# A change to a kernel

A Trainium2 kernel in raw Bass. Each change is traced through the code before it is run; then its result is given, and at the end why.

## The inputs

From the reference program:

~~~python
D_MODEL = 1024
BATCH = 1
SEQ = 256
DEPTH = 1
GRID_W = 64
CTX_LEN = 256
MIX_W = D_MODEL
POOL_W = MIX_W // 2
SSM_W = MIX_W - POOL_W
POOL_WINDOWS = (2, 4, 8, 16)
POOL_GROUPS = len(POOL_WINDOWS)
POOL_GW = POOL_W // POOL_GROUPS
SSM_GROUP = 16
SSM_GROUPS = SSM_W // SSM_GROUP
SSM_STATE = 64
N_EXPERTS = 32
N_EXPERT_GROUPS = 4
EXPERTS_PER_GROUP = N_EXPERTS // N_EXPERT_GROUPS
TOP_K = 2
D_EXPERT = D_MODEL // 2
ROUTE_BLOCK = 128
EPS = 1e-6
DT_MIN = 0.001
DT_MAX = 0.1
N_MOD = 6
kernel_name = "hybrid_pool_s5_moe_prefix_dit"
_drawn_inputs = setup_inputs
def setup_inputs(seed: int = 0) -> dict:
    key = jax.random.key(seed)
    ks = jax.random.split(key, 32)
    nrm = lambda k, shape, s: jax.random.normal(k, shape, jnp.float32) * s
    D = D_MODEL
    G, P, I = SSM_GROUPS, SSM_STATE, SSM_GROUP
    a_im_init = jnp.broadcast_to(math.pi * jnp.arange(P, dtype=jnp.float32), (DEPTH, 2, G, P))
    return {
        "x": nrm(ks[0], (BATCH, SEQ, D), 1.0),
        "c": nrm(ks[1], (BATCH, D), 1.0),
        "ctx": nrm(ks[2], (BATCH, CTX_LEN, D), 1.0),
        "c_ctx": nrm(ks[3], (D,), 1.0),
        "w_mod": nrm(ks[4], (DEPTH, D, N_MOD * D), 0.5 * D ** -0.5),
        "b_mod": nrm(ks[5], (DEPTH, N_MOD * D), 0.02),
        "g_mix": 1.0 + nrm(ks[6], (DEPTH, D), 0.02),
        "g_ffn": 1.0 + nrm(ks[7], (DEPTH, D), 0.02),
        "w_in": nrm(ks[8], (DEPTH, D, MIX_W), D ** -0.5),
        "w_out": nrm(ks[9], (DEPTH, MIX_W, D), MIX_W ** -0.5),
        "w_pool": nrm(ks[10], (DEPTH, POOL_GROUPS, POOL_GW, POOL_GW), POOL_GW ** -0.5),
        "s_pool": 1.0 + nrm(ks[11], (DEPTH, POOL_W), 0.02),
        "ssm_a_re": -0.5 + nrm(ks[12], (DEPTH, 2, G, P), 0.01),
        "ssm_a_im": a_im_init + nrm(ks[13], (DEPTH, 2, G, P), 0.01),
        "ssm_log_dt": jax.random.uniform(ks[14], (DEPTH, 2, G), jnp.float32, math.log(DT_MIN), math.log(DT_MAX)),
        "ssm_b_re": nrm(ks[15], (DEPTH, 2, G, P, I), (2 * I) ** -0.5),
        "ssm_b_im": nrm(ks[16], (DEPTH, 2, G, P, I), (2 * I) ** -0.5),
        "ssm_c_re": nrm(ks[17], (DEPTH, 2, G, I, P), (2 * P) ** -0.5),
        "ssm_c_im": nrm(ks[18], (DEPTH, 2, G, I, P), (2 * P) ** -0.5),
        "ssm_d": nrm(ks[19], (DEPTH, SSM_W), 1.0),
        "w_glu": nrm(ks[20], (DEPTH, SSM_W, SSM_W), SSM_W ** -0.5),
        "b_glu": nrm(ks[21], (DEPTH, SSM_W), 0.02),
        "w_router": nrm(ks[22], (D, N_EXPERTS), D ** -0.5),
        "b_router": nrm(ks[23], (N_EXPERTS,), 0.01),
        "w_gate": nrm(ks[24], (DEPTH, N_EXPERTS, D, D_EXPERT), D ** -0.5),
        "w_up": nrm(ks[25], (DEPTH, N_EXPERTS, D, D_EXPERT), D ** -0.5),
        "w_down": nrm(ks[26], (DEPTH, N_EXPERTS, D_EXPERT, D), D_EXPERT ** -0.5),
        "g_final": 1.0 + nrm(ks[27], (D,), 0.02),
    }
def setup_inputs(seed=0):
    import zlib
    import numpy as np
    out = dict(_drawn_inputs(seed))
    spreads = {}
    factors = {'ctx': 47.864,
     'c_ctx': 29.344,
     'g_mix': 3.061,
     's_pool': 3.651,
     'ssm_a_re': 62.56,
     'ssm_a_im': 19.977,
     'ssm_log_dt': 27.597,
     'ssm_b_re': 24.272,
     'ssm_b_im': 29.68,
     'ssm_c_re': 58.885,
     'ssm_c_im': 23.416,
     'b_glu': 46.817,
     'g_final': 9.646,
     'g_ffn': 4.044}
    for name, (base, spread) in spreads.items():
        noise = np.random.default_rng([zlib.crc32(name.encode()), seed]).standard_normal(out[name].shape)
        drawn = base * np.exp(spread * noise) if base else spread * noise
        out[name] = __import__('jax').numpy.asarray(drawn.astype(out[name].dtype))
    for name, factor in factors.items():
        out[name] = (out[name] * factor).astype(out[name].dtype)
    return out
~~~

## The kernel

This version passes the check below. Parts that the changes do not touch are left out, as marked.

~~~python
import itertools
import math
from contextlib import ExitStack
import numpy as np
import concourse.bass as bass
from concourse import mybir
ALU = mybir.AluOpType
ACT = mybir.ActivationFunctionType
AX = mybir.AxisListType
F32 = mybir.dt.float32
I32 = mybir.dt.int32
P = 128
# ... lines 13 to 16 left out
SLOTS = 32
BIG = 65536.0
HUGE = 1e30
# ... lines 20 to 25 left out
C_ID, C_UP, C_ONE, C_IOTA, C_STACK, C_COLS = 0, 128, 256, 384, 512, 544
# ... lines 27 to 40 left out
        row, at = t // GRID, t % GRID
# ... lines 42 to 45 left out
def hybrid_block(nc, x, ctx, w_mod, columns, ssm_bc, b_mod_rows, w_in, w_out, w_pool, w_glu, w_router, b_router,
                 w_gate, w_up, w_down, g_final, consts, pool_consts, out):
    D = x.shape[2]
    KD = D // P
    T = x.shape[1]
    NT = T // P
    NE = w_router.shape[1]
    NGRP = 4
    EPG = NE // NGRP
# ... lines 55 to 61 left out
    with ExitStack() as stack:
# ... lines 63 to 65 left out
        def S(name):
            if name not in sems:
                sems[name] = stack.enter_context(nc.semaphore(name))
            return sems[name]
# ... lines 70 to 86 left out
        ms2, rstd2, ms3 = small[:, 12:16], small[:, 16:20], small[:, 20:24]
        ps = stack.enter_context(nc.psum_tensor("ps", [P, 8, 512], F32))
        ident = cst[:, C_ID:C_ID + P]
        upper = cst[:, C_UP:C_UP + P]
        ones = cst[:, C_ONE:C_ONE + P]
        iota = cst[:, C_IOTA:C_IOTA + 4 * SLOTS]
        stack4 = cst[:, C_STACK:C_STACK + NE]
# ... lines 94 to 104 left out
        wo_pool = wts[:, 8192:12288].rearrange("p (k n) -> p k n", k=4)
        wo_ssm = wts[:, 20480:24576].rearrange("p (k n) -> p k n", k=4)
        wglu = wts[:, 16384:18432].rearrange("p (k n) -> p k n", k=4)
        cat = wts[:, 18432:20480].rearrange("p (k t) -> p k t", k=KD)
# ... lines 109 to 124 left out
        modrow = mr[:, :].rearrange("p (r n) -> p r n", r=3)
# ... lines 126 to 130 left out
        wrt = wr[:, 0:KD * NE].rearrange("p (k e) -> p k e", k=KD)
        acc = cb[:, 0:2048]
# ... lines 133 to 142 left out
        x2 = rc[:, 6144:8192].rearrange("p (t d) -> p t d", t=NT)
        xn2 = ra[:, 0:2048].rearrange("p (t d) -> p t d", t=NT)
        h2P = ra[:, 0:2048].rearrange("p (t k q) -> p t k q", t=NT, k=KD)
        hn = [ra[:, 5120:6144], rc[:, 3072:4096]]
        g1x = [ra[:, 5120:6144], rc[:, 2048:3072]]
        xaT = ra[:, 2048:4096].rearrange("p (t k q) -> p t k q", t=NT, k=KD)
# ... lines 149 to 156 left out
        rt = cb[:, 2048:4096]
        NCOL = 4 * NE + 4
# ... lines 159 to 169 left out
        brb = rt[:, 0:NE]
        sc = rt[:, 32:96].rearrange("p (t e) -> p t e", t=NT)
        sel = rt[:, 96:160].rearrange("p (t e) -> p t e", t=NT)
        one1 = rt[:, 160:224].rearrange("p (t e) -> p t e", t=NT)
        one2 = rt[:, 224:288].rearrange("p (t e) -> p t e", t=NT)
        msk = rt[:, 288:352].rearrange("p (t e) -> p t e", t=NT)
        gw = rt[:, 352:416].rearrange("p (t e) -> p t e", t=NT)
        top8 = rt[:, 416:480].rearrange("p (t g n) -> p t g n", t=NT, g=NGRP)
        gs = rt[:, 480:488].rearrange("p (t g) -> p t g", t=NT)
        gm = rt[:, 488:496].rearrange("p (t g) -> p t g", t=NT)
        rank = rt[:, 496:528]
# ... lines 181 to 186 stand in the diff
        ctmp = wr[:, KD * NE:].rearrange("p (k e) -> p k e", k=KD)
        Wg = [wts[:, 12288 * b:12288 * b + 4096].rearrange("p (k f) -> p k f", k=KD) for b in range(2)]
        Wu = [wts[:, 12288 * b + 4096:12288 * b + 8192].rearrange("p (k f) -> p k f", k=KD) for b in range(2)]
        early = [r2[:, :].rearrange("p (k f) -> p k f", k=KD // 2), cb[:, 0:2048].rearrange("p (k f) -> p k f", k=KD // 2)]
# ... lines 191 to 199 left out
        def gu_load(eng, b, e, half, which="gate up"):
            at = slice(4 * F * half, 4 * F * half + 4 * F)
            for name, dst, src in (("gate", Wg, w_gate), ("up", Wu, w_up)):
                if name in which:
                    eng.dma_start(dst[b].rearrange("p k f -> p (k f)")[:, at],
                                  src[0, e].rearrange("(p k) f -> p (k f)", k=KD)[:, at]).then_inc(S(f"gu_in{b}{half}"), 16)
# ... lines 206 to 208 left out
        def down_load(eng, four, half, which=range(4)):
            at = slice(2 * D * half, 2 * D * half + 2 * D)
            for j in which:
                eng.dma_start(Wd[j].rearrange("p k d -> p (k d)")[:, at],
                              w_down[0, four(j)].rearrange("(p k) d -> p (k d)", k=FC)[:, at]).then_inc(S(f"down_in{half}"), 16)
        def down_load_one(eng, four, f, which, done, c0=slice(0, 1024)):
            for j in which:
                eng.dma_start(Wd[j][:, f, c0], w_down[0, four(j)].rearrange("(p k) d -> p k d", k=FC)[:, f, c0]).then_inc(S(done), 16)
# ... lines 217 to 225 left out
        def _(sp):
            sp.dma_start(vt[:, :], columns).then_inc(S("vec_in"), 16)
            sp.dma_start(modrow[0:97:32], b_mod_rows.rearrange("j (r n) -> j r n", r=3)).then_inc(S("bmod_in"), 16)
# ... lines 229 to 246 left out
            def last_third(j, gate):
                cols = slice(2048 * 2 + D * gate, 2048 * 2 + D * gate + D)
                sp.dma_start(wm2[j].rearrange("p (a n) -> p a n", a=2),
                             w_mod[0, 2 * j * P:2 * (j + 1) * P, cols].rearrange("(a p) n -> p a n", a=2)).then_inc(S(f"wblock_in{j}"), 16)
# ... lines 251 to 253 left out
            sp.dma_start(wo_ssm, w_out[0].rearrange("(k p) n -> p k n", p=P)[:, 4:8, :]).then_inc(S("wo_ssm_in"), 16)
# ... lines 255 to 267 left out
            sp.dma_start(wo_pool, w_out_v[:, 0:4, :]).then_inc(S("wo_pool_in"), 16)
# ... lines 269 to 275 left out
            sp.dma_start(gffb, row_dram[1:2, 0:D].broadcast_to([P, D])).then_inc(S("gff_in"), 16)
# ... lines 277 to 279 left out
            sp.dma_start(ra[:, 6144:8192], row_dram[0:1].broadcast_to([P, 2048])).then_inc(S("g1_in"), 16)
            sp.dma_start(sh2c, row_dram[0, D:2 * D].rearrange("(p k) -> p k", k=KD)).then_inc(S("sh2c_in"), 16)
            sp.wait_ge(S("pool_mm"), 2)
            gu_load(sp, 0, 0, 0, "up")
            for j in range(4):
                sp.wait_ge(S("mod2_used"), 2 * j + 2)
                last_third(j, 1)
            sp.wait_ge(S("y_mm"), 1)
            for t in range(NT):
                sp.dma_start(x2[:, t, :], x[0, t * P:(t + 1) * P]).then_inc(S("xres_in"), 16)
            gu_load(sp, 0, 0, 1, "up")
            sp.wait_ge(S("hp_ready"), 1)
            for half in range(2):
                gu_load(sp, 1, 1, half, "gate")
# ... lines 294 to 296 left out
            sp.wait_ge(S("mix_pool"), 1)
            for half in range(2):
                down_load(sp, lambda j: j, half, (0,))
            sp.wait_ge(S("mod2_used"), KD + 6)
# ... lines 301 to 318 stand in the diff
                    for half in range(2):
                        sp.wait_ge(S("gu_half"), 8 * i + 2 * b + half + 1)
                        gu_load(sp, b, (4 * i + 2 + b) % NE, half)
            def downs(i, half):
                sp.wait_ge(S("down_mm" if half else "down_half"), 4 * i if half else i)
                down_load(sp, lambda j: (4 * i + j) % NE, half)
            def next_two(i):
                for b in range(2):
                    for half in range(2):
                        sp.wait_ge(S("gu_half"), 8 * i + 4 + 2 * b + half + 1)
                        gu_load(sp, b, (4 * i + 4 + b) % NE, half)
# ... lines 330 to 333 left out
            for half in range(2):
                sp.wait_ge(S("gu_half"), 3 + half)
                gu_load(sp, 1, 3, half)
            sp.wait_ge(S("gu_half"), 6)
            gu_load(sp, 0, 4, 1)
            for half in range(2):
                sp.wait_ge(S("gu_half"), 7 + half)
                gu_load(sp, 1, 5, half)
# ... lines 342 to 346 left out
            last_four = sp.value_load(pairs[0:1, 0:1], min_val=NE // 4 - 1, max_val=NE - 1)
# ... lines 348 to 352 left out
            def last_down(j):
                return (4 * last_four + j) % NE
# ... lines 355 to 361 left out
            for h in range(2):
                down_load_one(sp, last_down, 3, range(4), f"down_last{h}", slice(512 * h, 512 * h + 512))
# ... lines 364 to 370 left out
        def _(gp):
            gp.memset(cb[:, 2048:4096], 0.0).then_inc(S("cb_zero"), 1)
            gp.wait_ge(S("consts_set"), 2)
            for t in range(4):
                gp.wait_ge(S("ss_ready"), t + 1)
                gp.tensor_scalar(ms[:, t:t + 1], ms[:, t:t + 1], 1.0 / D, EPS, ALU.mult, ALU.add).then_inc(S("ms_ready"), 1)
# ... lines 377 to 379 left out
            def step(ins):
                steps[0] += 1
                ins.then_inc(S("pw_step"), 1)
# ... lines 383 to 387 left out
            for rr, h in ((0, 1), (1, 0), (1, 1)):
                g = slice(8 * h, 8 * h + 8)
                pr = LPv[:, 1, 0, g, 0:L].unsqueeze(3).broadcast_to([P, 8, L, SG])
                pi = LPv[:, 1, 1, g, 0:L].unsqueeze(3).broadcast_to([P, 8, L, SG])
                br_ = Br[:, 1, 0, g].unsqueeze(2).broadcast_to([P, 8, L, SG])
                bi_ = Br[:, 1, 1, g].unsqueeze(2).broadcast_to([P, 8, L, SG])
# ... lines 394 to 421 left out
                step(gp.tensor_copy(pw_im[k][:, 32:64], pi))
            gp.sem_inc(S("pw_ready"), 1)
            gp.wait_ge(S("mo_powers"), 1)
# ... lines 425 to 440 stand in the diff
                gp.wait_ge(S("ms2_ready"), t + 1)
                gp.tensor_tensor(rstd2[:, t:t + 1], ms2[:, t:t + 1], mhalf, ALU.pow).then_inc(S("rstd2_ready"), 1)
            gp.wait_ge(S("gu_half"), 5)
            gp.dma_start(gfb, g_final.rearrange("(a d) -> a d", a=1).broadcast_to([P, D])).then_inc(S("gf_in"), 16)
            for t in range(NT):
                gp.wait_ge(S("ss2_ready"), NT + t + 1)
                gp.tensor_scalar(ms3[:, t:t + 1], ms3[:, t:t + 1], float(D * EPS), None, ALU.add).then_inc(S("ms2_ready"), 1)
            for t in range(NT):
# ... lines 449 to 452 left out
                gp.tensor_tensor(rstd2[:, 2 + t:3 + t], ms3[:, t:t + 1], mhalf, ALU.pow).then_inc(S("rstd2_ready"), 1)
        @block.tensor
        def _(pe):
            def mod_chunk(r, k, bank):
                n = r * KD + k
                if k == 0:
                    pe.wait_ge(S("bmod_in"), 16)
                    for j in range(4):
                        pe.matmul(ps[32 * j:32 * j + 32, bank, :], ones[32 * j:32 * j + 1, 0:32],
                                  modrow[32 * j:32 * j + 1, r, :], start=True, stop=False)
# ... lines 463 to 467 left out
                for j in range(4):
                    mm = pe.matmul(ps[32 * j:32 * j + 32, bank, :], silc[:, k, :], w[:, 512 * j:512 * j + 512],
                                   start=False, stop=(k == KD - 1))
                mm.then_inc(S("mod_used"), 1)
            def mod_turn(r, bank):
                pe.wait_ge(S("modrow"), r + 1)
                for b in range(4):
                    mm = pe.transpose(ps[:, bank, 128 * b:128 * b + 128], modrow[:, r, 128 * b:128 * b + 128], ident)
                mm.then_inc(S("mod_t"), 1)
            def turn_sa(at):
# ... lines 478 to 487 left out
                for g in range(4):
                    mm = pe.transpose(ps[:, at % 2, 128 * g:128 * g + 128],
                                      SA[:, d, r, 4 * g4 + g].rearrange("p s j -> p (s j)"), ident)
                mm.then_inc(S("sa_t"), 1)
            def turn_x(k):
                if k >= 2:
                    pe.wait_ge(S("xt_copy"), k - 1)
                for t in range(4):
                    mm = pe.transpose(ps[:, 5 + k % 2, 128 * t:128 * t + 128], xc[:, t, P * k:P * k + P], ident)
# ... lines 497 to 576 left out
            def state_inputs(h):
                pe.wait_ge(S(f"u8_in{h}"), 16 * L)
                for n in range(4 * h, 4 * h + 4):
# ... lines 580 to 586 left out
                    for g in range(8):
                        gpair = 8 * h + g
                        for a in range(2):
                            grp = 2 * gpair + a
                            mm = pe.matmul(ps[64 * a:64 * a + 64, S_BANK[n % 3], 64 * g:64 * g + 64],
                                           ST[:, h, d, r, g, 64 * a:64 * a + 64],
                                           U8[:, grp % 8, grp // 8].rearrange("p h c -> p (h c)"),
                                           start=True, stop=True, skip_group_check=True)
# ... lines 595 to 625 left out
            for g in range(4):
                for t in range(NT):
                    at = 256 * (g % 2) + P * t
                    mm = pe.matmul(ps[:, 2 + g // 2, at:at + P], uP[:, t, P * g:P * g + P], pmat[:, g, :],
                                   start=True, stop=True, skip_group_check=True)
# ... lines 631 to 634 left out
            for g in range(4):
                mm = pe.matmul(ps[:, g // 2, 256 * (g % 2):256 * (g % 2) + 256], wpool[:, g, :], pT[:, g, :],
                               start=True, stop=True, skip_group_check=True)
            mm.then_inc(S("pool_mm"), 1)
            for g in range(8):
                for q in range(4):
                    grp = 8 * q + g
# ... lines 642 to 656 stand in the diff
                    for r in range(2):
                        for q in range(4):
                            for a in range(2):
                                g = 2 * m + a
                                mm = pe.matmul(ps[32 * q:32 * q + 32, 4 + a, 128 * m:128 * m + 128],
                                               HP[64 * a:64 * a + 64, r, 16 * d + 4 * q + m, :],
# ... lines 663 to 688 stand in the diff
            for q in range(4):
                pe.wait_ge(S("gelu"), q + 1)
                if q == 0:
                    pe.wait_ge(S("ysum_ready"), 4)
                for m in range(4):
                    mm = pe.matmul(ps[:, 4 + m // 2, 256 * (m % 2):256 * (m % 2) + 256], wglu[:, q, P * m:P * m + P],
                                   G[:, q].rearrange("p t c -> p (t c)"), start=(q == 0 and m % 2 == 0), stop=(q == 3),
# ... lines 696 to 744 stand in the diff
            counts = ps[:, 5, 0:4 * NE]
# ... lines 746 to 752 stand in the diff
                for k in (2 * r, 2 * r + 1):
                    for t in range(NT):
                        o = ps[:, GATHER[r], 256 * (k % 2):256 * (k % 2) + 256].rearrange("p (e t s) -> p t e s", e=4, t=NT)[:, t]
                        mm = pe.matmul(o, h2P[:, t, k, :], Pm[:, t], start=True, stop=True, skip_group_check=True)
                mm.then_inc(S("gather_mm"), 1)
            def scatter(h):
                for t in range(NT):
# ... lines 760 to 769 stand in the diff
                    pe.wait_ge(S("gu_copy"), 4 * i + j - 1)
                for k in range(KD):
                    ahead = early_half and k < 4
                    if ahead and k == 0:
# ... lines 774 to 782 left out
                    gate_k, up_k = (early[0][:, k, :], early[1][:, k, :]) if ahead else (Wg[b][:, k, :], Wu[b][:, k, :])
                    pe.matmul(ps[0:64, 4 + b, :], st, gate_k, start=(k == 0), stop=(k == KD - 1))
                    mm = pe.matmul(ps[64:128, 4 + b, :], st, up_k, start=(k == 0), stop=(k == KD - 1))
                    if k % 4 == 3:
# ... lines 787 to 793 stand in the diff
                pe.wait_ge(S("gu_copy"), 4 * i + j + 1)
                if j >= 2:
                    pe.wait_ge(S("hid_ready"), 4 * i + j - 1)
                for f in range(FC):
                    mm = pe.transpose(ps[:, 6 + j % 2, P * f:P * f + P], gu[:, j % 2, P * f:P * f + P], ident)
                mm.then_inc(S("hid_turn"), 1)
            def turn_gates(i):
                pe.wait_ge(S("gates"), i + 1)
                pe.wait_ge(S("gu_copy"), 4 * i + 4)
                for t in range(NT):
                    mm = pe.transpose(ps[:, 5, P * t:P * t + P], PG[:, t].rearrange("p e s -> p (e s)"), ident)
                mm.then_inc(S("pt_turn"), 1)
            def last_scatter(h, i):
                pe.wait_ge(S("pt_copy"), i + 1)
                for t in range(NT):
                    pe.wait_ge(S("out_copy"), 4 * i + 5 + 2 * h + t)
                    pe.matmul(ps[:, 2 * t + h, :], PT[:, t, :], oS[:, 2 * h + t, :], start=False, stop=True,
                              skip_group_check=True).then_inc(S("y_ready"), 1)
            def down(i, last):
                pe.wait_ge(S("hid_ready"), 4 * i + 4)
                for f in range(FC):
# ... lines 815 to 818 left out
                    for n in range(4):
# ... lines 820 to 825 left out
                        for j in range(4):
                            mm = pe.matmul(ps[32 * j:32 * j + 32, BANKS[n], :], hid[:, j, f, SLOTS * t:SLOTS * t + SLOTS],
                                           Wd[j][:, f, 512 * h:512 * h + 512], start=(f == 0), stop=(f == FC - 1),
                                           skip_group_check=True)
# ... lines 830 to 833 left out
            def four(i, last, first=False):
# ... lines 835 to 849 left out
                down(i, last)
                if not last:
                    pe.wait_ge(S("slots"), i + 2)
                    for r in range(2):
# ... lines 854 to 859 stand in the diff
                four(i, False)
            four(last_four, True)
            last_scatter(1, last_four)
        @block.scalar
        def _(act):
# ... lines 865 to 874 left out
            act.dma_start(row_dram[1, 0:D].rearrange("(p k) -> p k", k=KD), columns[:, V_GF:V_GF + KD]).then_inc(S("gff_row"), 16)
# ... lines 876 to 891 left out
            def copy_st(at):
                n = TURNS[at]
                act.wait_ge(S("sa_t"), at + 1)
                act.copy(ST[:, n // 2 % 2, n // 8, n // 4 % 2, 4 * (n % 2):4 * (n % 2) + 4, :],
# ... lines 896 to 907 left out
            def mod_rows(r, bank):
                act.wait_ge(S("mod_used"), KD * (r + 1))
                act.copy(modrow[:, r, :], ps[:, bank, :]).then_inc(S("modrow"), 1)
            def mod_columns(bank):
                act.wait_ge(S("mod_t"), 1)
                v = ps[:, bank, :].rearrange("p (b j m) -> p j b m", b=4, j=4)
                o = mcol[:, 0:32].rearrange("p (j b q) -> p j b q", j=4, b=4)
                for j in (2, 3):
                    mm = act.activation(o[:, j], v[:, j, :, 0:2], ACT.Identity, bias=ones[:, 0:1])
                mm.then_inc(S("mod_col"), 1)
                for j in (0, 1):
                    mm = act.copy(o[:, j], v[:, j, :, 0:2])
# ... lines 920 to 942 left out
            def take_states(h):
                for n in range(4 * h, 4 * h + 4):
# ... lines 945 to 951 left out
                    else:
                        act.copy(dst[:, :, 0:NC], v[:, :, 0:NC][:, :, ::-1])
                        mm = act.copy(dst[:, :, NC:2 * NC], v[:, :, NC:2 * NC][:, :, ::-1])
# ... lines 955 to 963 left out
            def toeplitz(ts):
                for t in ts:
                    act.wait_ge(S("kt_t"), t + 1)
                    act.copy(TT[:, t, :], ps[:, 2 + t % 2, :]).then_inc(S("kt_ready"), 1)
# ... lines 968 to 974 left out
            def up_copy(t):
                act.wait_ge(S("u_pool_mm"), t + 1)
                act.copy(uP[:, t, :], ps[:, t, :]).then_inc(S("uP_copy"), 1)
# ... lines 978 to 980 left out
            act.copy(pT, ps[:, 2:4, :].rearrange("p a (g t) -> p (a g) t", g=2)).then_inc(S("pT_copy"), 1)
            mod_rows(1, 6)
            act.wait_ge(S("modrow"), 2)
            act.dma_start(row_dram[0].rearrange("(j n) -> j n", j=4), modrow[0:97:32, 1, :]).then_inc(S("mod1_row"), 16)
            act.wait_ge(S("pool_mm"), 1)
            for g in range(4):
                mm = act.activation(cat[:, g, :], ps[:, g // 2, 256 * (g % 2):256 * (g % 2) + 256], ACT.Copy,
# ... lines 988 to 990 left out
            for a in range(2):
                mm = act.copy(ysb.rearrange("p (t g a i) -> p a g t i", g=4, a=2, t=L)[:, a],
# ... lines 993 to 1001 left out
            act.wait_ge(S("shift_mm"), 1)
            act.copy(cvec, ps[:, 6, 0:NE]).then_inc(S("shift_copy"), 1)
            def square(t):
                act.wait_ge(S("x2_ready"), t + 1)
                act.activation(ra[:, 4096:5120], x2[:, t, :], ACT.Square, accum_out=ms2[:, t:t + 1]).then_inc(S("ss2_ready"), 1)
            def take_rows(t, half):
                act.wait_ge(S("xa_t"), 2 * t + half + 1)
                act.copy(xaT[:, t, 4 * half:4 * half + 4, :],
                         ps[:, 4 + 2 * t + half, :].rearrange("p (k q) -> p k q", k=4)).then_inc(S("xat_act"), 1)
# ... lines 1011 to 1014 left out
            act.wait_ge(S("ss2_ready"), 1)
            square(1)
            act.wait_ge(S("logits"), NT)
# ... lines 1018 to 1023 stand in the diff
                act.copy(xm[:, 2 * r:2 * r + 2], ps[:, GATHER[r], :].rearrange("p (k e s) -> p k e s", k=2, e=4)).then_inc(S("xm_ready"), 1)
            def take_gate_up(i, j):
                act.wait_ge(S("gu_half"), 8 * i + 2 * j + 2)
                act.copy(gu[:, j % 2, :].rearrange("p (f q) -> p q f", f=FC),
# ... lines 1028 to 1032 left out
            def four(i):
# ... lines 1034 to 1044 left out
                act.copy(PT, ps[:, 5, 0:T].rearrange("p (t n) -> p t n", t=NT)).then_inc(S("pt_copy"), 1)
# ... lines 1046 to 1051 left out
            last_four = act.value_load(pairs[0:1, 0:1], min_val=NE // 4 - 1, max_val=NE - 1)
# ... lines 1053 to 1061 left out
            for h in range(2):
# ... lines 1063 to 1065 left out
                act.mul(v, v, rstd2[:, 2:3]).then_inc(S("fin_act"), 1)
# ... lines 1067 to 1070 left out
        def _(dve):
            chain = [0]
            def link(ins):
                chain[0] += 1
                ins.then_inc(S("dve_link"), 1)
                dve.wait_ge(S("dve_link"), chain[0])
            def tt(o, a, b, op):
                return dve.tensor_tensor(o, a, b, op)
# ... lines 1079 to 1185 left out
            def half(v, h):
# ... lines 1187 to 1189 left out
            def advance(steps, h):
                views = []
                for prev, cur, k, n, a, b in steps:
# ... lines 1193 to 1198 left out
                    ins = tt(av, pv, factor(pw_re[k], h, n), ALU.mult)
                    views.append((av, bv, cv))
                link(ins)
                for av, bv, cv in views:
                    ins = tt(av, av, cv, ALU.add)
                link(ins)
                for av, bv, cv in views:
                    ins = tt(cv, av, bv, ALU.add)
# ... lines 1207 to 1231 left out
            for k in range(4):
                if k == 0:
                    for d in range(2):
                        ins = dve.tensor_copy(HPd[d][:, 0], pair(Ev)[:, :, :, 16 * d:16 * d + 16])
                    continue
                for r in range(2):
                    tt(b8[:, :, 32 * r:32 * r + 32], Ev[:, :, 32 * (1 - r):32 * (1 - r) + 32],
                       pw_im[k - 1][:, 32 * r:32 * r + 32].unsqueeze(1).broadcast_to([P, 8, 32]), ALU.mult)
                link(tt(a8, Ev, pw_re[k - 1].unsqueeze(1).broadcast_to([P, 8, 64]), ALU.mult))
                link(tt(a8, a8, S4[:, k - 1, 8:16], ALU.add))
                for d in range(2):
                    ins = tt(HPd[d][:, k], pair(a8)[:, :, :, 16 * d:16 * d + 16], pair(b8)[:, :, :, 16 * d:16 * d + 16], ALU.add)
                if k < 3:
                    link(ins)
            ins.then_inc(S("hp_ready"), 1)
            def mod_sum(k, gate):
                dve.wait_ge(S(f"wblock_in{k // 2}"), 16 * (gate + 2))
                w = silc[:, k, 0:1]
                src = wm2[k // 2][:, D * (k % 2):D * (k % 2) + D]
                dst = acc[:, D * gate:D * gate + D]
                if k == 0:
                    dve.tensor_scalar(dst, src, w, None, ALU.mult).then_inc(S("mod2_used"), 1)
                else:
                    dve.wait_ge(S("mod2_used"), KD * gate + k)
                    dve.scalar_tensor_tensor(dst, src, w, dst, ALU.mult, ALU.add).then_inc(S("mod2_used"), 1)
# ... lines 1257 to 1269 left out
            dve.scalar_tensor_tensor(A2b.rearrange("p (k q) -> p k q", k=KD), ps[:, 6:8, :].rearrange("p a (k q) -> p (a k) q", q=P), 1.0,
                                     gffb.rearrange("p (q k) -> p k q", k=KD), ALU.add, ALU.mult).then_inc(S("a2b_ready"), 1)
# ... lines 1272 to 1275 left out
            link(tt(ctmp, ctmp, sh2c.unsqueeze(2).broadcast_to([P, KD, NE]), ALU.mult))
            dve.tensor_reduce(cpart, ctmp.rearrange("p k e -> p e k"), AX.X, ALU.add).then_inc(S("shift_prod"), 1)
            for m in range(4):
                dve.wait_ge(S("sig_ready"), m + 1)
# ... lines 1280 to 1325 stand in the diff
            for t in range(NT):
                for g in range(NGRP):
                    ins = dve.max(top8[:, t, g, :], sel[:, t, EPG * g:EPG * g + EPG])
            link(ins)
            link(tt(gs, top8[:, :, :, 0], top8[:, :, :, 1], ALU.add))
            def first_best(dst, score, rank, n):
                link(dve.tensor_reduce(best, score, AX.X, ALU.max))
                for t in range(NT):
                    ins = dve.scalar_tensor_tensor(dst[:, t], score[:, t], best[:, t:t + 1], rank, ALU.is_equal, ALU.mult)
                link(ins)
                link(dve.tensor_reduce(best, dst, AX.X, ALU.max))
                link(tt(dst, dst, best.unsqueeze(2).broadcast_to([P, NT, n]), ALU.is_equal))
            first_best(gm, gs, rank[:, 0:NGRP], NGRP)
            gmx = gm.unsqueeze(3).broadcast_to([P, NT, NGRP, EPG])
# ... lines 1340 to 1372 stand in the diff
                dve.tensor_copy(wx[:, :, NE * n:NE * n + NE], gw)
            dve.memset(posx[:, :, 4 * NE:NCOL], BIG)
            link(dve.memset(wx[:, :, 4 * NE:NCOL], 0.0))
            dve.wait_ge(S("passes_ready"), 1)
            last_four = dve.value_load(pairs[0:1, 0:1], min_val=NE // 4 - 1, max_val=NE - 1)
# ... lines 1378 to 1401 left out
            def times_gf(at):
                t, h = HALVES[at]
                dve.wait_ge(S("ss2_ready"), NT + at + 1)
                c0 = slice(512 * h, 512 * h + 512)
                dve.scalar_tensor_tensor(xn2[:, t, c0], ps[:, 2 * t + h, :], ROOT_D, gfb[:, c0],
# ... lines 1407 to 1415 left out
            for h in range(2):
                v = xn2[:, 1, 512 * h:512 * h + 512]
                dve.tensor_scalar(v, v, rstd2[:, 3:4], None, ALU.mult).then_inc(S("fin_ready"), 1)
# ... lines 1419 to 1422 left out
def lay_out(inputs):
# ... lines 1424 to 1427 left out
    cols = [a[n].reshape(-1, P).T for n in ("c", "c_ctx", "g_mix", "g_ffn", "s_pool", "ssm_d", "b_glu")]
    cols.append(a["b_mod"].reshape(6, -1, P)[4].T)
    cols += [by_state(a["ssm_a_re"]), by_state(a["ssm_a_im"])]
    cols.append(by_state(np.broadcast_to(a["ssm_log_dt"][0][:, :, None], (2, 32, 64))))
    r["columns"] = np.ascontiguousarray(np.concatenate(cols, axis=1))
# ... lines 1433 to 1453 left out
~~~

## The check

Each version is built for the chip and then run in the instruction-level simulator with its race detector on. The run must end, and the outputs must be finite and agree with the reference within bounds. A version can fail by a data race, a semaphore race, a deadlock, NaN or inf, wrong values, a read of memory that it has not written, or a refusal by the build. The simulator fills memory that was never written with NaN and refuses most reads of bytes that still belong to an earlier tile.

## Change 1, to the kernel above

~~~diff
--- before.py
+++ after.py
@@ -181,6 +181,8 @@
         best = rt[:, 528:530]
         pcount = rt[:, 530:531]
         lg = rt[:, 1312:1376].rearrange("p (t e) -> p t e", t=NT)
+        lgp = rt[:, 1376:1632].rearrange("p (t q) -> p t q", t=NT)
+        two = rt[:, 1632:1648].rearrange("p (t n) -> p t n", t=NT)
         sh2c = aux[:, 16:24]
         cvec = aux[:, 32:64]
         cpart = aux[:, 64:96]
@@ -301,18 +303,18 @@
             gu_load(sp, 0, 0, 0, "gate")
             gu_load(sp, 0, 0, 1, "gate")
             early_load(sp, 0, w_gate)
-            sp.wait_ge(S("mix_mm"), 4)
+            sp.wait_ge(S("mix_mm"), 5)
             gu_load(sp, 1, 1, 1, "up")
             for half in range(2):
                 down_load(sp, lambda j: j, half, (1,))
-            sp.wait_ge(S("xa_ready"), 3)
+            sp.wait_ge(S("xa_ready"), 5)
             down_load(sp, lambda j: j, 0, (2,))
             sp.wait_ge(S("gate_mm"), 1)
             early_load(sp, 1, w_up)
-            sp.wait_ge(S("outs_started"), 1)
+            sp.wait_ge(S("outs_started"), NT)
             sp.wait_ge(S("ss2_ready"), NT)
             down_load(sp, lambda j: j, 1, (3,))
-            sp.wait_ge(S("h2_rows"), 2 * NT)
+            sp.wait_ge(S("h2_rows"), 5)
             down_load(sp, lambda j: j, 1, (2,))
             def second_two(i):
                 for b in range(2):
@@ -425,16 +427,17 @@
             gp.dma_start(pmat, pool_consts.rearrange("p (g t) -> p g t", g=4)).then_inc(S("pmat_in"), 16)
             gp.dma_start(wrt, w_router.rearrange("(k p) e -> p k e", p=P)).then_inc(S("wr_in"), 16)
             gp.dma_start(ctmp, w_router.rearrange("(p k) e -> p k e", k=KD)).then_inc(S("wr2_in"), 16)
-            def mod_bias():
-                gp.wait_ge(S("mod2_used"), KD)
-                for j in range(2):
+            def mod_bias(gate):
+                for j in (2 * gate, 2 * gate + 1):
                     a = acc[32 * j:32 * j + 1, 512 * j:512 * j + 512]
                     gp.tensor_tensor(a, a, modrow[32 * j:32 * j + 1, 2, :], ALU.add).then_inc(S("mod2_sum"), 1)
                     gp.wait_ge(S("mod2_sum"), j + 1)
             gp.wait_ge(S("bmod_in"), 16)
-            mod_bias()
+            gp.wait_ge(S("mod2_used"), KD)
+            mod_bias(0)
             gp.wait_ge(S("mod2_used"), 2 * KD)
             gp.dma_start(brb, b_router.rearrange("(a d) -> a d", a=1).broadcast_to([P, NE])).then_inc(S("br_in"), 16)
+            mod_bias(1)
             for t in range(NT):
                 gp.wait_ge(S("ss2_ready"), t + 1)
                 gp.tensor_scalar(ms2[:, t:t + 1], ms2[:, t:t + 1], 1.0 / D, EPS, ALU.mult, ALU.add).then_inc(S("ms2_ready"), 1)
@@ -642,15 +645,18 @@
                     mm = pe.matmul(ps[32 * q:32 * q + 32, 4 + g % 2, 128 * (g // 2):128 * (g // 2) + 128], U8[:, g, q, 1, :],
                                    TT[:, :, SG * grp:SG * grp + SG], start=(g < 2), stop=False, skip_group_check=True)
             mm.then_inc(S("pool_mm"), 1)
-            def mix_pool(n, ks=range(4)):
+            def mix_pool(n, ks=range(4), bank=None, cols=slice(0, 512)):
+                o = ps[:, n if bank is None else bank, 0:cols.stop - cols.start]
                 for k in ks:
-                    mm = pe.matmul(ps[:, n, :], cat[:, k, P * (n // 2):P * (n // 2) + P],
-                                   wo_pool[:, k, 512 * (n % 2):512 * (n % 2) + 512], start=(k == 0), stop=False)
+                    c0 = 512 * (n % 2)
+                    mm = pe.matmul(o, cat[:, k, P * (n // 2):P * (n // 2) + P], wo_pool[:, k, c0 + cols.start:c0 + cols.stop],
+                                   start=(k == 0), stop=False)
                 return mm
             pe.wait_ge(S("wo_pool_in"), 16)
             pe.wait_ge(S("cat_pool"), 1)
             mix_pool(0)
             mix_pool(1)
+            mix_pool(2, (0,))
             pe.wait_ge(S("hp_ready"), 1)
             for m in range(4):
                 for d in range(2):
@@ -663,26 +669,24 @@
                                                MO[64 * a:64 * a + 64, d, r, 4 * q + m, :],
                                                start=False, stop=(d == 1 and r == 1), skip_group_check=True)
                 if m < 3:
-                    mix_pool(2, (m,))
+                    mix_pool(2, (m + 1,))
             mm.then_inc(S("y_mm"), 1)
-            mix_pool(2, (3,))
             mix_pool(3, (0,))
             pe.wait_ge(S("ysb_ready"), 1)
             for t in range(L):
                 mm = pe.transpose(ps[:, 4 + t // 4, 128 * (t % 4):128 * (t % 4) + 128], ysb[:, P * t:P * t + P], ident)
             mm.then_inc(S("y_t"), 1)
-            mix_pool(3, (1,))
+            mix_pool(3, (1, 2, 3), cols=slice(0, 256))
             def scale_product():
                 pe.wait_ge(S("mod2_sum"), 2)
                 for h in range(2):
                     mm = pe.matmul(ps[:, 6 + h, :], ones, acc[:, 512 * h:512 * h + 512], start=True, stop=True)
                 return mm
             def gate_product():
-                pe.wait_ge(S("mod2_used"), 2 * KD)
+                pe.wait_ge(S("mod2_sum"), 4)
                 for h in range(2):
                     j = 2 + h
-                    pe.matmul(ps[:, 6 + h, :], ones[32 * j:32 * j + 1, :], modrow[32 * j:32 * j + 1, 2, :], start=True, stop=False)
-                    mm = pe.matmul(ps[:, 6 + h, :], ones, acc[:, 512 * j:512 * j + 512], start=False, stop=True)
+                    mm = pe.matmul(ps[:, 6 + h, :], ones, acc[:, 512 * j:512 * j + 512], start=True, stop=True)
                 return mm
             scale_product().then_inc(S("scale_mm"), 1)
             pe.wait_ge(S("wglu_in"), 16)
@@ -696,49 +700,55 @@
                                    skip_group_check=True)
                     if q == 3 and m % 2:
                         mm.then_inc(S("glu_mm"), 1)
-            mix_pool(3, (2, 3)).then_inc(S("mix_pool"), 1)
-            def start_output(n):
-                t = n // 2
-                pe.wait_ge(S("x2_ready"), t + 1)
-                return pe.matmul(ps[:, n, :], ident, x2[:, t, 512 * (n % 2):512 * (n % 2) + 512], start=True, stop=False,
-                                 skip_group_check=True)
-            def turn_rows(t, half):
-                pe.wait_ge(S("xa_ready"), 1 if t == 0 else 2 + half)
-                for k in range(4 * half, 4 * half + 4):
-                    mm = pe.transpose(ps[:, 4 + 2 * t + half, 128 * (k % 4):128 * (k % 4) + 128],
-                                      hn[t][:, P * k:P * k + P], ident)
+            pe.wait_ge(S("a2b_ready"), 1)
+            mix_pool(3, range(4), 7, slice(256, 512)).then_inc(S("mix_pool"), 1)
+            def turn_rows(t, ks, bank):
+                for k in ks:
+                    mm = pe.transpose(ps[:, bank, 128 * (k % 4):128 * (k % 4) + 128], hn[t][:, P * k:P * k + P], ident)
                 mm.then_inc(S("xa_t"), 1)
-            def logits(t):
-                for k in range(KD):
-                    if t == 0 or k < 4:
-                        pe.wait_ge(S("xat_act"), 2 if t == 0 else 3)
-                    else:
-                        pe.wait_ge(S("xat_dve"), 1)
-                    mm = pe.matmul(ps[:, 4 + t, 0:NE], xaT[:, t, k, :], wrt[:, k, :], start=(k == 0), stop=(k == KD - 1))
-                mm.then_inc(S("logit_mm"), 1)
-            pe.wait_ge(S("wo_ssm_in"), 16)
-            for n in range(4):
+            def logits(t, ks):
+                for k in ks:
+                    q = k % 4
+                    mm = pe.matmul(ps[32 * q:32 * q + 32, 7 - t, 0:P], wrt[:, k, :], xaT[:, t, k, :],
+                                   start=(k < 4), stop=(k >= 4), skip_group_check=True)
+                return mm
+            def mix_ssm(n, bank, cols=slice(0, 512)):
                 for k in range(4):
                     if n == 0:
                         pe.wait_ge(S("cat_ssm"), k + 1)
-                    mm = pe.matmul(ps[:, n, :], cat[:, 4 + k, P * (n // 2):P * (n // 2) + P],
-                                   wo_ssm[:, k, 512 * (n % 2):512 * (n % 2) + 512], start=False, stop=(k == 3))
-                    if n == 0 and k == 3:
-                        pe.wait_ge(S("a2b_ready"), 1)
-                        pe.wait_ge(S("shift_prod"), 1)
-                        pe.matmul(ps[:, 6, 0:NE], ones, cpart, start=True, stop=True).then_inc(S("shift_mm"), 1)
-                    if n == 3 and k == 1:
-                        turn_rows(0, 0)
-                        turn_rows(0, 1)
-                mm.then_inc(S("mix_mm"), 1)
+                    c0 = 512 * (n % 2)
+                    mm = pe.matmul(ps[:, bank, 0:cols.stop - cols.start], cat[:, 4 + k, P * (n // 2):P * (n // 2) + P],
+                                   wo_ssm[:, k, c0 + cols.start:c0 + cols.stop], start=False, stop=(k == 3))
+                return mm
+            pe.wait_ge(S("wo_ssm_in"), 16)
+            mix_ssm(0, 0).then_inc(S("mix_mm"), 1)
+            pe.wait_ge(S("shift_prod"), 1)
+            pe.matmul(ps[:, 6, 0:NE], ones, cpart, start=True, stop=True).then_inc(S("shift_mm"), 1)
+            mix_ssm(1, 1).then_inc(S("mix_mm"), 1)
+            mix_ssm(2, 2).then_inc(S("mix_mm"), 1)
+            mix_ssm(3, 3, slice(0, 256)).then_inc(S("mix_mm"), 1)
+            for half in range(2):
+                pe.wait_ge(S("xa_ready"), half + 1)
+                turn_rows(0, range(4 * half, 4 * half + 4), 4 + half)
+            mix_ssm(3, 7, slice(256, 512)).then_inc(S("mix_mm"), 1)
             pe.wait_ge(S("shift_copy"), 1)
-            turn_rows(1, 0)
+            pe.wait_ge(S("xa_ready"), 3)
+            turn_rows(1, range(0, 4), 6)
+            pe.wait_ge(S("xat_act"), 2)
+            pe.wait_ge(S("xa_ready"), 4)
+            turn_rows(1, range(4, 6), 4)
+            pe.wait_ge(S("xa_ready"), 5)
+            turn_rows(1, range(6, 8), 5)
             pe.wait_ge(S("wr_in"), 16)
-            logits(0)
-            turn_rows(1, 1)
-            logits(1)
-            start_output(0)
-            start_output(1)
+            logits(0, range(KD)).then_inc(S("logit_mm"), 1)
+            pe.wait_ge(S("xat_act"), 3)
+            logits(1, range(4))
+            pe.wait_ge(S("turned"), 2)
+            logits(1, range(4, KD)).then_inc(S("logit_mm"), 1)
+            for t in range(NT):
+                pe.wait_ge(S("turned"), t + 3)
+                pe.matmul(ps[:, 4 + t, 0:NE], lgp[:, t, :], stack4, start=True, stop=True,
+                          skip_group_check=True).then_inc(S("logit_mm"), 1)
             gate_product().then_inc(S("gate_mm"), 1)
             pe.wait_ge(S("score"), 1)
             pe.wait_ge(S("chosen"), 1)
@@ -746,7 +756,6 @@
             pe.matmul(counts[:, 0:2 * NE], upper, msk.rearrange("p t e -> p (t e)"), start=True, stop=False, skip_group_check=True)
             pe.matmul(counts[:, 2 * NE:4 * NE], ones, msk.rearrange("p t e -> p (t e)"), start=False, stop=True,
                       skip_group_check=True).then_inc(S("count_mm"), 1)
-            start_output(2)
             BANKS = (6, 7, 4, 5)
             GATHER = (6, 7, 5, 6)
             def gather(r):
@@ -760,10 +769,10 @@
                     pe.matmul(ps[:, 2 * t + h, :], PT[:, t, :], oS[:, 2 * h + t, :], start=False, stop=False, skip_group_check=True)
             pe.wait_ge(S("g2_ready"), 1)
             pe.wait_ge(S("slots"), 1)
-            pe.wait_ge(S("h2_rows"), NT)
+            pe.wait_ge(S("h2_rows"), 2)
             gather(0)
+            pe.wait_ge(S("h2_rows"), 3)
             gather(1)
-            start_output(3).then_inc(S("outs_started"), 1)
             def gate_up(i, j, early_half=False):
                 b = j % 2
                 if j >= 2:
@@ -787,7 +796,7 @@
                         mm.then_inc(S("gu_half"), 1)
                     if j == 0 and k == 3:
                         pe.wait_ge(S("out_copy"), 4 * i + 4)
-                        pe.wait_ge(S("h2_rows"), 2 * NT)
+                        pe.wait_ge(S("h2_rows"), 5)
                         gather(2)
                         gather(3)
             def turn_hidden(i, j):
@@ -854,6 +863,7 @@
                         pe.wait_ge(S("out_copy"), 4 * i + 5 + r)
                         gather(r)
             four(0, False, True)
+            pe.wait_ge(S("outs_started"), NT)
             pe.wait_ge(S("passes_ready"), 1)
             last_four = pe.value_load(pairs[0:1, 0:1], min_val=NE // 4 - 1, max_val=NE - 1)
             with pe.Fori(1, last_four) as i:
@@ -1018,6 +1028,8 @@
             act.activation(sc.rearrange("p t e -> p (t e)"), lg.rearrange("p t e -> p (t e)"), ACT.Sigmoid).then_inc(S("score"), 1)
             act.wait_ge(S("gate_mm"), 1)
             act.copy(g2b, ps[:, 6:8, :].rearrange("p a n -> p (a n)")).then_inc(S("g2_ready"), 1)
+            for t in range(NT):
+                act.copy(ps[:, 2 * t:2 * t + 2, :].rearrange("p a n -> p (a n)"), x2[:, t, :]).then_inc(S("outs_started"), 1)
             GATHER = (6, 7, 5, 6)
             def take_gathered(n, r):
                 act.wait_ge(S("gather_mm"), n + r + 1)
@@ -1280,46 +1292,62 @@
                 tt(cat[:, 4 + m, :].rearrange("p (c t) -> p t c", t=L), G[:, m], sg[:, m], ALU.mult).then_inc(S("cat_ssm"), 1)
             for k in range(4, KD):
                 mod_sum(k, 1)
+            link(dve.tensor_scalar(rank, iota[:, 0:NE], -1.0, float(NE), ALU.mult, ALU.add))
             def residual(t, at, n):
                 tmp = g1x[t][:, at:at + n]
-                v = ps[:, 2 * t:2 * t + 2, :].rearrange("p a n -> p (a n)")[:, at:at + n]
+                v = ps[:, 7, 0:256] if (t, at) == (1, 768) else ps[:, 2 * t:2 * t + 2, :].rearrange("p a n -> p (a n)")[:, at:at + n]
                 link(tt(tmp, v, g1b[:, at:at + n], ALU.mult))
                 return tt(x2[:, t, at:at + n], x2[:, t, at:at + n], tmp, ALU.add)
-            def rows(t, half):
+            def rows(t, ks):
                 dve.wait_ge(S("rstd2_ready"), t + 1)
-                ks = slice(4 * half, 4 * half + 4)
                 dve.scalar_tensor_tensor(h2P[:, t, ks].rearrange("p k q -> p q k"), hn[t].rearrange("p (q k) -> p q k", k=KD)[:, :, ks],
                                          rstd2[:, t:t + 1], sh2b.rearrange("p (q k) -> p q k", k=KD)[:, :, ks],
                                          ALU.mult, ALU.add).then_inc(S("h2_rows"), 1)
             def scaled(t, at, n):
                 tt(hn[t][:, at:at + n], x2[:, t, at:at + n], A2b[:, at:at + n], ALU.mult).then_inc(S("xa_ready"), 1)
+            def take_logits(t):
+                dve.wait_ge(S("logit_mm"), t + 1)
+                dve.tensor_copy(lgp[:, t, :], ps[:, 7 - t, 0:P]).then_inc(S("turned"), 1)
             def logit(t):
                 dve.wait_ge(S("rstd2_ready"), t + 1)
                 dve.wait_ge(S("shift_copy"), 1)
-                dve.wait_ge(S("logit_mm"), t + 1)
-                dve.scalar_tensor_tensor(lg[:, t], ps[:, 4 + t, 0:NE], rstd2[:, t:t + 1], cvec, ALU.mult, ALU.add).then_inc(S("logits"), 1)
+                dve.wait_ge(S("logit_mm"), NT + t + 1)
+                dve.scalar_tensor_tensor(lg[:, t], ps[:, 4 + t, 0:NE], rstd2[:, t:t + 1], cvec,
+                                         ALU.mult, ALU.add).then_inc(S("logits"), 1)
+            def take_turned(ks, n):
+                dve.wait_ge(S("xa_t"), n)
+                at = slice(128 * (ks.start - 4), 128 * (ks.stop - 4))
+                dve.tensor_copy(xaT[:, 1, ks, :], ps[:, ks.start // 2 + 2, at].rearrange("p (k q) -> p k q", q=128)).then_inc(S("turned"), 1)
             dve.wait_ge(S("a2b_ready"), 1)
             dve.wait_ge(S("g1_in"), 16)
+            dve.wait_ge(S("xres_in"), 16 * NT)
+            dve.wait_ge(S("mix_mm"), 1)
+            link(residual(0, 0, 512))
+            scaled(0, 0, 512)
             dve.wait_ge(S("mix_mm"), 2)
-            dve.wait_ge(S("xres_in"), 16 * NT)
-            residual(0, 0, D).then_inc(S("x2_ready"), 1)
+            residual(0, 512, 512).then_inc(S("x2_ready"), 1)
             dve.wait_ge(S("x2_ready"), 1)
-            scaled(0, 0, D)
+            scaled(0, 512, 512)
             dve.wait_ge(S("mix_mm"), 3)
             link(residual(1, 0, 512))
             scaled(1, 0, 512)
-            rows(0, 0)
             dve.wait_ge(S("mix_mm"), 4)
-            residual(1, 512, 512).then_inc(S("x2_ready"), 1)
+            link(residual(1, 512, 256))
+            scaled(1, 512, 256)
+            dve.wait_ge(S("xa_ready"), 2)
+            rows(0, slice(0, 4))
+            dve.wait_ge(S("mix_mm"), 5)
+            residual(1, 768, 256).then_inc(S("x2_ready"), 1)
             dve.wait_ge(S("x2_ready"), 2)
-            scaled(1, 512, 512)
-            dve.wait_ge(S("xa_t"), 4)
-            dve.tensor_copy(xaT[:, 1, 4:8, :], ps[:, 7, :].rearrange("p (k q) -> p k q", k=4)).then_inc(S("xat_dve"), 1)
-            dve.wait_ge(S("xa_ready"), 3)
+            scaled(1, 768, 256)
+            take_turned(slice(4, 6), 4)
+            take_turned(slice(6, 8), 5)
+            take_logits(0)
+            take_logits(1)
             logit(0)
             logit(1)
-            rows(1, 0)
-            link(dve.tensor_scalar(rank, iota[:, 0:NE], -1.0, float(NE), ALU.mult, ALU.add))
+            dve.wait_ge(S("xa_ready"), 5)
+            rows(1, slice(0, 2))
             dve.wait_ge(S("br_in"), 16)
             dve.wait_ge(S("score"), 1)
             link(tt(sel, sc, brb.unsqueeze(1).broadcast_to([P, NT, NE]), ALU.add))
@@ -1340,33 +1368,41 @@
             sel4 = sel.rearrange("p t (g e) -> p t g e", g=NGRP)
             link(dve.tensor_scalar(gm, gm, 2 * HUGE, -HUGE, ALU.mult, ALU.add))
             link(tt(sel4, sel4, gmx, ALU.min))
-            first_best(one1, sel, rank, NE)
-            link(dve.scalar_tensor_tensor(sel.rearrange("p t e -> p (t e)"), one1.rearrange("p t e -> p (t e)"), -HUGE * 4,
-                                          sel.rearrange("p t e -> p (t e)"), ALU.mult, ALU.add))
-            first_best(one2, sel, rank, NE)
-            tt(msk, one1, one2, ALU.add).then_inc(S("chosen"), 1)
+            for t in range(NT):
+                ins = dve.max(two[:, t], sel[:, t])
+            link(ins)
+            for t in range(NT):
+                dve.scalar_tensor_tensor(one1[:, t], sel[:, t], two[:, t, 1:2], rank, ALU.is_ge, ALU.mult)
+            link(tt(one2, sel, two[:, :, 1:2].broadcast_to([P, NT, NE]), ALU.is_gt))
+            link(dve.scalar_tensor_tensor(one1.rearrange("p t e -> p (t e)"), one2.rearrange("p t e -> p (t e)"), 2.0 * NE,
+                                          one1.rearrange("p t e -> p (t e)"), ALU.mult, ALU.add))
+            for t in range(NT):
+                ins = dve.max(two[:, t], one1[:, t])
+            link(ins)
+            tt(msk, one1, two[:, :, 1:2].broadcast_to([P, NT, NE]), ALU.is_ge).then_inc(S("chosen"), 1)
             dve.wait_ge(S("chosen"), 1)
+            dve.tensor_scalar(sel, msk, -BIG, BIG, ALU.mult, ALU.add)
             link(tt(gw, msk, sc, ALU.mult))
             link(dve.tensor_reduce(best, gw, AX.X, ALU.add))
-            link(dve.reciprocal(best, best))
-            link(tt(gw, gw, best.unsqueeze(2).broadcast_to([P, NT, NE]), ALU.mult))
             iota4 = iota.rearrange("p (e s) -> p e s", e=4).unsqueeze(1).broadcast_to([P, NT, 4, SLOTS])
             def columns(v, at):
                 return v[:, :, at].unsqueeze(3).broadcast_to([P, NT, 4, SLOTS])
-            link(dve.tensor_scalar(sel, msk, -BIG, BIG, ALU.mult, ALU.add))
             dve.wait_ge(S("count_mm"), 1)
             link(tt(posx[:, :, 0:NE], sel, ps[:, 5, 0:2 * NE].rearrange("p (t e) -> p t e", t=NT), ALU.add))
             dve.wait_ge(S("gate_mm"), 1)
             dve.sem_inc(S("out_copy"), 4)
             tt(Pm, iota4, columns(posx, slice(0, 4)), ALU.is_equal).then_inc(S("slots"), 1)
+            rows(1, slice(2, 4))
+            link(dve.reciprocal(best, best))
+            link(tt(gw, gw, best.unsqueeze(2).broadcast_to([P, NT, NE]), ALU.mult))
             link(dve.tensor_reduce(best[:, 0:1], ps[:, 5, 2 * NE:4 * NE], AX.X, ALU.max))
+            rows(0, slice(4, 8))
+            rows(1, slice(4, 8))
             link(dve.tensor_scalar(best[:, 1:2], best[:, 0:1], float(SLOTS), None, ALU.is_gt))
             for n in (2, 3):
                 link(dve.tensor_scalar(pcount, best[:, 0:1], float(SLOTS * n), None, ALU.is_gt))
                 link(tt(best[:, 1:2], best[:, 1:2], pcount, ALU.add))
             dve.tensor_scalar(pairs[:, 0:1], best[:, 1:2], float(NE // 4), float(NE // 4 - 1), ALU.mult, ALU.add).then_inc(S("passes_ready"), 1)
-            rows(0, 1)
-            rows(1, 1)
             for n in range(4):
                 if n:
                     dve.tensor_scalar(posx[:, :, NE * n:NE * n + NE], posx[:, :, 0:NE], float(-SLOTS * n), None, ALU.add)
~~~

### Trace

1. Hunks in order.
- `lgp`, `two`: new views at rt 1376:1632 and 1632:1648.
- sp: thresholds `mix_mm` 5, `xa_ready` 5, `outs_started` NT, `h2_rows` 5.
- gp: `mod_bias(gate)` is also run for gate 1 on acc columns 1024:2048, taking `mod2_sum` to 4.
- pe mixing: `mix_pool` gains a bank and columns; output 3 is split between bank 3 (0:256) and bank 7 (256:512).
- pe `gate_product`: the bias matmul goes.
- pe router: `start_output` goes; `turn_rows`, `logits`, `mix_ssm` are new; banks 4 to 7; `turned` replaces `xat_dve`.
- pe gathers: `h2_rows` 2, 3, 5; `outs_started` is waited on after `four(0, ...)`.
- act: copies x2 into banks 0 to 3.
- dve: finer residual pieces, `take_turned`, `take_logits`, rank written earlier, top-2 by `dve.max`, rows in five parts.

2. Counts. `scaled` runs five times: (0,0), (0,512), (1,0), (1,512), (1,768), so `xa_ready` ends at 5. `mix_mm` is incremented by outputs 0, 1, 2, the left of 3 and the right of 3: 5. `rows` runs (0,0:4), (1,0:2), (1,2:4), (0,4:8), (1,4:8): 5. gather(0) reads k 0,1 of both tiles and waits for 2; gather(1) reads k 2,3 and waits for 3; gathers 2 and 3 wait for 5. `turned` is 1, 2 from `take_turned` and 3, 4 from `take_logits`. `logit_mm` is 1, 2 from the partial logits and 3, 4 from the stack4 products, and `logit` waits for `NT + t + 1`. All agree, and each counter has one incrementing engine.

3. Does `mod_bias(1)` add the right values once? For j=2, row 64 of columns 1024:1536 gets modrow[64:65, 2]; for j=3, row 96 of 1536:2048. The ones product sums all partitions, so the bias enters once, as the removed matmul gave. gp waits for `mod2_used` 2*KD, which is the last `mod_sum(7, 1)`, and pe waits for `mod2_sum` 4. scale_product reads only columns 0:1024. Early weights land in acc only after `gate_mm`.

4. Split output 3. `mix_pool(3, (0,))` writes bank 3, 0:512, start=True; then k=1..3 accumulate on 0:256. Columns 256:512 keep an abandoned k=0 partial. The real right half starts at k=0 in bank 7, 0:256, with rhs columns 768:1024, and `mix_ssm(3, 7, slice(256, 512))` finishes it. `residual` reads `ps[:, 7, 0:256]` for (1,768) and bank 3 columns 0:256 for (1,512). Bank 7 held the scale product, read by the A2b instruction; `pe.wait_ge(S("a2b_ready"), 1)` stands before the new start. A2b needs scale_mm, which is earlier on pe, so the printed lines give no cycle.

5. `mix_pool(2, (0,))` now runs before `hp_ready`. Bank 2's last printed reader is act's pT copy. The pool products into banks 0 and 1 consume pT, and `cat_pool` follows act's evacuation after that copy on its in-order queue. Bank 2 is free; the k sequence 0, then 1, 2, 3 is complete.

6. Transposes. Tile 0 goes to banks 4 and 5. Tile 1: k 0..3 to bank 6 after `shift_copy`, k 4,5 to bank 4 columns 0:256, k 6,7 to bank 5 columns 256:512. Banks 4 and 5 are rewritten after `xat_act` 2, so act has evacuated tile 0. `take_turned(slice(4, 6), 4)` gives bank 4, columns 0:256; slice(6,8) gives bank 5, 256:512. They match. Act's calls to take_rows are left out; the old `xat_act` 3 for tile 1's first half is consistent with three calls.

7. Partial logits. For q=k%4, `ps[32q:32q+32, 7-t, 0:P]` receives k=q with start and k=q+4 accumulating. The Trainium skill's PSUM page says start clears bits per bank and written quadrant, so four starts in one bank do not disturb each other. Bank 7: dve's residual read precedes `xa_ready` 5, which pe has waited for. Bank 6: `xat_act` 3. The final products write banks 4 and 5, read earlier by take_turned; pe has passed `turned` 2. gate_product rewrites 6 and 7 after `turned` 4. `lgp[:, t, :]` as lhsT with stack4 gives [token, expert] if stack4 is four stacked identities; its fill is left out, though name and width (128 by 32) suit that.

8. Circular waits around `rows(0, slice(0, 4))`, placed before x2_ready 2? It needs `rstd2_ready` 1, hence square(0), hence x2_ready 1, already given. The ms2 and pow lines on gp share one loop body by indentation, so tile 0 does not wait for tile 1. pe reaching `mix_mm` 5 needs only `xa_ready` 2. No cycle.

9. Aliases. hn[0] and g1x[0] are both ra[5120:6144]. The first half is scaled after its linked residual; the second half's tmp lies at 512:1024, so transposes of the first half are untouched. `rows(0, ...)` strides across all of hn[0] and follows `xa_ready` 2. Rank's earlier write follows the last mod_sum, the point at which brb's DMA also enters rt. The neighbours of lgp and two in rt are partly left out.

10. Output seeding by act. A nonzero ScalarE seed accumulates only where the written bit is set, per the Trainium skill's PSUM page. Banks 0, 1, 2 have all 512 columns set by mixing. Bank 3: the k=0 matmul of step 4 covered 0:512, so 256:512 is set too, and no later start touches banks 0 to 3 in printed lines. The accumulation therefore adds onto x2. Order: square(1) waited for x2_ready 2, after every residual read of those banks, and act runs the copies later. Scatter follows `outs_started` NT, provided four(0) with first=True scatters nothing; that body is left out. sp's overwrite of x2 is also held by `outs_started` NT.

11. Top two. `two[:, t, 1]` is the second value. one1 = (sel >= second)*rank, plus 64 where strictly greater. With a tie at the top, no entry gets 64 and the two lowest indices win; with a tie for second, the best holds 64+rank and the lowest tied index follows. Ranks 1..32 are distinct, so msk has exactly two entries. Links precede each dependent read.

12. Bank 5 counts: `dve.sem_inc(S("out_copy"), 4)` precedes the max reduction of bank 5. gather(2) writes bank 5 but also waits for `h2_rows` 5, and both late rows follow the linked reduction. best is inverted and consumed into gw, linked, before best[:, 0:1] is reused.

13. Weighing. No fault stands. The riskiest new access is act's seed in bank 3 columns 256:512, closed by the full-width `mix_pool(3, (0,))`. Remaining doubts are a group check on that half-closed bank, stack4's contents and the rt layout, all out of sight. The forecast is a pass.

Verdict before the run: it passes the check (chance of passing: 80 in 100).

### Result

The version passed the check. It also gave the right result on a Trainium2 chip.

## Why change 1 passed

A near version failed with a data race:

~~~text
PsumBankConflict: PSUM bank conflict (core 0): PE WRITE(ps) and the earlier DVE READ(ps) both use PSUM bank 5, partitions 0-31, and nothing orders them: the earlier instruction is DVE instruction #327 and engine PE is only synchronized with DVE instructions through #326.
Prior Instruction I-3192 : DVE TensorReduce out=[dt.float32@cb_set+2576:[[4096, 128], [1, 1]]] in=[dt.float32@ps_set+2624:[[4096, 128], [1, 64]]] op=AluOpType.max axis=AxisListType.X  update:S[dve_link]++1
[cut]
~~~

From that version to this one:

~~~diff
--- before.py
+++ after.py
@@ -1396,7 +1396,7 @@
             link(dve.reciprocal(best, best))
             link(tt(gw, gw, best.unsqueeze(2).broadcast_to([P, NT, NE]), ALU.mult))
+            link(dve.tensor_reduce(best[:, 0:1], ps[:, 5, 2 * NE:4 * NE], AX.X, ALU.max))
             rows(0, slice(4, 8))
             rows(1, slice(4, 8))
-            link(dve.tensor_reduce(best[:, 0:1], ps[:, 5, 2 * NE:4 * NE], AX.X, ALU.max))
             link(dve.tensor_scalar(best[:, 1:2], best[:, 0:1], float(SLOTS), None, ALU.is_gt))
             for n in (2, 3):
~~~

The version holds because DVE's last read of bank 5's counts is completed before PE is released to write bank 5 again. The reader is `link(dve.tensor_reduce(best[:, 0:1], ps[:, 5, 2 * NE:4 * NE], AX.X, ALU.max))`. The next PE writer there is most likely `gather(2)`, since `GATHER = (6, 7, 5, 6)` sends it to bank 5.

`gather(2)` waits for `out_copy`, but `dve.sem_inc(S("out_copy"), 4)` comes before the reduction and so does not cover it. The only cover in the printed lines is `pe.wait_ge(S("h2_rows"), 5)`. The fourth and fifth increments come from `rows(0, slice(4, 8))` and `rows(1, slice(4, 8))`. With the reduction linked ahead of both, DVE has waited for its completion before either is issued.

In the near version the reduction stood after both `rows`. The fifth increment then said nothing of it: the message names DVE instruction #327, a `TensorReduce` with max over 64 elements, and says PE is synchronized only through #326, likely the last `rows`. The message gives the PE write no source line.

The rule, two engines on one bank and quadrant need an order, comes from the message and the Trainium skill's PSUM page.

The trace in hindsight. The forecast was right. Step 12 decided it: "both late rows follow the linked reduction" is exactly the order that the near version lacked. The final step ranked the seed in bank 3 as riskiest; the near run shows bank 5 to be a real edge.

No step that bears on the outcome is false; step 1 does call `turn_rows` and `logits` new, though the removed lines define both and the change rewrites them. Recounted: `xa_ready` 5, `mix_mm` 5, `h2_rows` 5, `turned` 4, `mod2_sum` 4, `logit_mm` 4.

Steps 6, 7, 9 and 10 leaned on left-out lines: act's third `take_rows`, the fill of `stack4`, the neighbours of `lgp` and `two`, and the body of `four` with `first=True`. The pass settles these for the simulator, and the chip gave the right result too, the seed on bank 3 included.

To carry over. When a PSUM read is moved in a kernel that reuses the bank, find the semaphore count that releases the next writer and check that the read completes before the increment that reaches that count; an earlier release such as `out_copy` does not cover it.
